# A change to a kernel

A Trainium2 kernel in raw Bass. Each change is traced through the code before it is run; then its result is given, and at the end why.

## The inputs

From the reference program:

~~~python
D_MODEL = 1024
BATCH = 1
SEQ = 512
DEPTH = 2
DEC_BATCH = 8
DEC_SEQ = 16
PAST_LEN = 256
CHUNK = 64
Q_BLOCK = 128
D_PLE = 256
N_HEADS_A = 8
QK_NOPE = 64
QK_ROPE = 32
V_HEAD = 64
KV_LORA = 128
Q_LORA = 256
WIDTH_A = N_HEADS_A * V_HEAD
CONV_CH = D_MODEL // 2
CONV_W = 31
CONV_STATE = CONV_W - 1
D_MIX = WIDTH_A + CONV_CH
D_IN = Q_LORA + KV_LORA + QK_ROPE + WIDTH_A + 2 * CONV_CH + CONV_CH
ROPE_THETA = 10000.0
ATTN_SCALE = (QK_NOPE + QK_ROPE) ** -0.5
EPS = 1e-6
NEG_INF = -1e30
kernel_name = "hymba_mla_conformer_stream_step"
_drawn_inputs = setup_inputs
def setup_inputs(seed: int = 0) -> dict:
    key = jax.random.key(seed)
    ks = jax.random.split(key, 24)
    f32 = jnp.float32
    def nrm(k, shape, scale=1.0):
        return jax.random.normal(k, shape, f32) * scale
    def gain(k, shape):
        return 1.0 + 0.05 * jax.random.normal(k, shape, f32)
    return {
        'x_prompt': nrm(ks[0], (BATCH, SEQ, D_MODEL)),
        'x_sample': nrm(ks[1], (DEC_BATCH, DEC_SEQ, D_MODEL)),
        'cache_ckv': nrm(ks[2], (DEPTH, DEC_BATCH, PAST_LEN, KV_LORA)),
        'cache_krope': nrm(ks[3], (DEPTH, DEC_BATCH, PAST_LEN, QK_ROPE)),
        'state_conv': nrm(ks[4], (DEPTH, DEC_BATCH, CONV_STATE, CONV_CH), 0.5),
        'p_prompt': nrm(ks[5], (DEPTH, BATCH, SEQ, D_PLE)),
        'p_sample': nrm(ks[6], (DEPTH, DEC_BATCH, DEC_SEQ, D_PLE)),
        'ln_in': gain(ks[7], (DEPTH, D_MODEL)),
        'w_in': nrm(ks[8], (DEPTH, D_MODEL, D_IN), D_MODEL ** -0.5),
        'ln_q': gain(ks[9], (DEPTH, Q_LORA)),
        'w_q_b': nrm(ks[10], (DEPTH, Q_LORA, N_HEADS_A * (QK_NOPE + QK_ROPE)), Q_LORA ** -0.5),
        'ln_kv': gain(ks[11], (DEPTH, KV_LORA)),
        'w_kv_b': nrm(ks[12], (DEPTH, KV_LORA, N_HEADS_A * (QK_NOPE + V_HEAD)), KV_LORA ** -0.5),
        'conv_w': nrm(ks[13], (DEPTH, CONV_W, CONV_CH), CONV_W ** -0.5),
        'conv_b': nrm(ks[14], (DEPTH, CONV_CH), 0.01),
        'ln_conv_g': gain(ks[15], (DEPTH, CONV_CH)),
        'ln_conv_b': nrm(ks[16], (DEPTH, CONV_CH), 0.01),
        'ln_out_a': gain(ks[17], (DEPTH, WIDTH_A)),
        'ln_out_c': gain(ks[18], (DEPTH, CONV_CH)),
        'w_out': nrm(ks[19], (DEPTH, D_MIX, D_MODEL), D_MIX ** -0.5),
        'w_pe': nrm(ks[20], (DEPTH, D_PLE, D_MODEL), D_PLE ** -0.5),
        'ln_pg': gain(ks[21], (DEPTH, D_MODEL)),
        'w_pg': nrm(ks[22], (DEPTH, D_MODEL, D_MODEL), D_MODEL ** -0.5),
        'ln_f': gain(ks[23], (D_MODEL,)),
    }
def setup_inputs(seed=0):
    import zlib
    import numpy as np
    out = dict(_drawn_inputs(seed))
    spreads = {}
    factors = {'conv_b': 3.813, 'ln_conv_b': 7.398, 'ln_pg': 5.656}
    for name, (base, spread) in spreads.items():
        noise = np.random.default_rng([zlib.crc32(name.encode()), seed]).standard_normal(out[name].shape)
        drawn = base * np.exp(spread * noise) if base else spread * noise
        out[name] = __import__('jax').numpy.asarray(drawn.astype(out[name].dtype))
    for name, factor in factors.items():
        out[name] = (out[name] * factor).astype(out[name].dtype)
    return out
~~~

## The kernel

This version passes the check below. Parts that the changes do not touch are left out, as marked.

~~~python
from contextlib import ExitStack
import concourse.bass as bass
from concourse import mybir
ALU = mybir.AluOpType
ACT = mybir.ActivationFunctionType
F32 = mybir.dt.float32
F32R = mybir.dt.float32r
I32 = mybir.dt.int32
BF16 = mybir.dt.bfloat16
P = 128
D = 1024
SEQ = 512
DEPTH = 2
NB, NS, PAST = 8, 16, 256
KEYS = PAST + NS
PLE = 256
HEADS, NOPE, ROPE, VH = 8, 64, 32, 64
# ... lines 18 to 24 left out
TILES = SEQ // P + 1
TOK = TILES * P
KT = D // P
# ... lines 28 to 30 left out
NZ = QLORA + LORA + ROPE
MAGIC = float(0x5F3759DF)
BLOCKS = ["u0", "zA", "u1", "ga", "gc", "cv", "pe0", "oa0", "pe1", "oa1", "oc0", "oc1", "pg0", "pg1"]
BLK = {(l, name): l * len(BLOCKS) + i for l in range(DEPTH) for i, name in enumerate(BLOCKS)}
# ... lines 35 to 38 left out
CHUNK = {c: j for j, c in enumerate(CHUNKS)}
PARTS = CHUNKS
PART = {c: i for i, c in enumerate(PARTS)}
PER_LAYER = len(PARTS) // DEPTH
UNITS = HEADS * (SEQ // P)
# ... lines 44 to 46 left out
for _n, _m in [*enumerate([4, 4, 4, 4, 4, 4, 3, 3]), ("prep", 4), *((NB + u, (1, 1, 2, 1)[u % 4]) for u in range(UNITS))]:
    FILL[_n] = HALVES[_next:_next + _m]
# ... lines 49 to 51 left out
for _u in (5, 13, 21):
    del SPLIT_AT[NB + _u]
for _n, _u in enumerate((2, 10, 18)):
    SPLIT_AT[NB + _u] = PART[0, "gc", _n + 1]
# ... lines 56 to 59 left out
TAP_AT = {x: i for i, x in enumerate(TAP_ORDER)}
_left = list(TAP_ORDER)
def _take(n):
    out = _left[:n]
    del _left[:n]
    return out
TAP = {place: _take(n) for place, n in zip(("z5", "z6", "z7", "z8", "z9", "l10", "l11", "q0", "q1", "g13"), (0, 4, 5, 5, 5, 6, 5, 2, 1, 8))}
# ... lines 67 to 73 stand in the diff
def shared_bank_plan():
    order = {"S": [], "T": [], "O": []}
    turn = [0]
    def cyc(*names):
        for n in names:
            order["STO"[turn[0] % 3]].append(n)
# ... lines 80 to 86 left out
    for l in range(DEPTH):
# ... lines 88 to 112 left out
        for u in range(UNITS):
# ... lines 114 to 136 left out
    return {n: (b, i) for b, names in order.items() for i, n in enumerate(names)}
def build(nc, a):
    ctx = ExitStack()
    plan = shared_bank_plan()
    with ctx:
# ... lines 142 to 145 left out
        XHI = sb("XHI", [P, TILES, KT, P], F32R)
        XLO = sb("XLO", [P, TILES, KT, P], F32R)
# ... lines 148 to 151 left out
        PTR = sb("PTR", [P, 2, TOK])
        UX = sb("UX", [P, 2, BLOCKS_16, STATE + NS])
# ... lines 154 to 176 left out
        CKR = sb("CKR", [P, CACHED, P])
# ... lines 178 to 183 left out
        IDENT = sb("IDENT", [P, P])
        ROPET = sb("ROPET", [P, 2, TOK - SEQ])
        ROPEK = sb("ROPEK", [P, TILES, 4, 16])
        MASK = sb("MASK", [P, 512], BF16)
        ZN = sb("ZN", [P, NB, LORA])
        MS = sb("MS", [P, 32])
# ... lines 190 to 195 stand in the diff
        COS8, SIN8 = QH[:, 0, :], OTOK[:, 4, :]
        QROT = [OTOK[:, x, :] for x in range(4)]
        NBIAS = sb("NBIAS", [P, NB + UNITS])
        SUMS = sb("SUMS", [P, NB + UNITS])
        RSUM = sb("RSUM", [P, NB + UNITS])
        SSUM = sb("SSUM", [P, HEADS])
# ... lines 202 to 207 left out
        def sem(name):
            return ctx.enter_context(nc.semaphore(name))
# ... lines 210 to 233 left out
        p_in = sem("p_in")
        p_high = sem("p_high")
        p_low = sem("p_low")
        wq_rot = sem("wq_rot")
        wqr_ready = sem("wqr_ready")
        lnconv_in = sem("lnconv_in")
# ... lines 240 to 245 stand in the diff
        exped = sem("exped")
        sums_out = sem("sums_out")
        sums_in = sem("sums_in")
        uk_cleared = sem("uk_cleared")
        new_rows_in = sem("new_rows_in")
        conv_done = sem("conv_done")
# ... lines 252 to 266 left out
        rope8_in = sem("rope8_in")
        q_rotated = sem("q_rotated")
        q_spilled = sem("q_spilled")
        q_rot_in = [sem(f"q_rot_in{slot}") for slot in range(3)]
        k_second = sem("k_second")
        lnf_in = sem("lnf_in")
# ... lines 273 to 279 stand in the diff
        def fill_wait(eng, name):
            b, i = plan[name]
            if i:
                eng.wait_ge(drained[b], i)
        def fill_inc(ins, name):
            ins.then_inc(filled[plan[name][0]], 1)
        def filled_wait(eng, name):
            b, i = plan[name]
            eng.wait_ge(filled[b], i + 1)
        def drain_inc(ins, name):
            ins.then_inc(drained[plan[name][0]], 1)
        def copied_wait(eng, name):
            b, i = plan[name]
            eng.wait_ge(drained[b], i + 1)
        class Chain:
            def __init__(self, eng, s):
                self.eng, self.s, self.n = eng, s, 0
            def link(self, ins):
# ... lines 298 to 307 stand in the diff
                chain.link(eng.tensor_scalar(dst.bitcast(I32), x.bitcast(I32), -0.5, MAGIC, ALU.mult, ALU.add))
            for k in [x for part in parts for x in ((0,), (1, 2))[part]]:
                chain.link(eng.tensor_tensor(tmp, dst, dst, ALU.mult))
                chain.link(eng.tensor_tensor(tmp, tmp, half, ALU.mult))
                last = eng.scalar_tensor_tensor(out=dst, in0=tmp, scalar=1.5, in1=dst, op0=ALU.add, op1=ALU.mult)
                if k < 2:
                    chain.link(last)
            return last
        AT_LAST = {PART[DEPTH - 1, "pg1", c]: c for c in range(4)}
        def split_place(i, low, k, n):
            if AT_LAST.get(i) == 2:
                return (XHI, XLO)[low][:, 2 * k:2 * k + 2, 0:2, :].rearrange("p t r e -> p t (r e)")
            slot = 0 if AT_LAST.get(i) == 3 else i % SPLIT
            return (WHI, WLO)[low][:, slot, k, 0:n]
        def raw_rows(i, raw, k):
            return raw[:, k, :].rearrange("p (a n) -> p a n", a=2) if AT_LAST.get(i) == 2 else raw[:, k, :]
        def part_used(eng, i):
            l, name, c = PARTS[i]
            if c == parts_of(name) - 1:
                eng.wait_ge(acc_filled[TILES - 1], BLK[l, name] + 1)
            else:
                eng.wait_ge(piece_used, sum(x[2] != parts_of(x[1]) - 1 for x in PARTS[:i + 1]))
# ... lines 330 to 347 left out
        sums_spill = nc.dram_tensor("sums_spill", (P, NB), F32, kind="Internal").ap()
# ... lines 349 to 352 left out
        def raw_wait(eng, j):
            eng.wait_ge(w_loaded[j % RAW], 16 * sum(transfers(x) for x in range(j % RAW, j + 1, RAW)))
        def load_piece(sp, j):
# ... lines 356 to 361 left out
            if name[0] == "u":
                src = a[w][l, 2 * P * c:2 * P * (c + 1), NZ + 512:NZ + 1536]
                src = src.rearrange("(k p) (g n) -> p k g n", p=P, g=2)[:, :, :, col - NZ - 512:col - NZ - 256]
                for k in range(2):
                    sp.dma_start(WR[:, j % RAW, k, :].rearrange("p (g n) -> p g n", g=2),
                                 src[:, k]).then_inc(signal if (j, k) != (0, 0) else w_first, 16)
                return
            c += first_rows(name)
            src = a[w][l, 2 * P * c:2 * P * (c + 1), col:col + n]
            sp.dma_start(WR[:, j % RAW, :, 0:n], src.rearrange("(k p) n -> p k n", p=P)).then_inc(signal, 16)
        def load_rows(eng, l):
            for name, g, n in (("ln_in", G_IN, 8), ("ln_pg", G_PG, 8), ("ln_out_a", G_OUT, 4),
                               ("ln_out_c", G_OUT + 4, 4), ("ln_q", G_Q, 2), ("conv_b", G_CB, 4)):
                eng.dma_start(ROWS[g:g + n, :], a[name][l].rearrange("(k p) -> k p", p=P)).then_inc(
                    gain_in if name == "ln_in" else rows_in, 16)
        def load_taps(eng, l):
            eng.dma_start(VT[0:TAPS, 1024:1536], a["conv_w"][l]).then_inc(taps_in, 16)
        def load_state(eng, l):
            eng.dma_start(VT[0:120, 0:1024].rearrange("p (a c) -> p a c", a=2),
                          a["state_conv"][l].rearrange("(a b) j c -> (b j) a c", a=2)).then_inc(state_in, 16)
        def load_wkv(eng, l):
            for x in range(2):
                src = a["w_kv_b"][l].rearrange("r (h x e) -> r x h e", x=2, h=HEADS)[:, x]
                eng.dma_start(WKV[:, x, :, :], src).then_inc(wkv_in, 16)
        def load_wq(eng, l):
            for k in range(2):
                src = a["w_q_b"][l, P * k:P * (k + 1), :].rearrange("p (g x e) -> p x g e", g=HEADS // 2, x=2)
                eng.dma_start(WQ[:, k, :, 128:224], src[:, 1]).then_inc(wq_in, 16)
                eng.dma_start(WQ[:, k, :, 64:128], src[:, 0, :, 0:NOPE]).then_inc(wq_in, 16)
                eng.dma_start(WQ[:, k, :, 0:ROPE], src[:, 0, :, NOPE:]).then_inc(wq_in, 16)
        def load_lnkv(eng, l):
            eng.dma_start(LNKV[:, :], a["ln_kv"][l].unsqueeze(0).to_broadcast([P, LORA])).then_inc(lnkv_in, 16)
        def load_cache(pool, l, s):
            slot = s % CACHED
            src = a["cache_ckv"][l, s]
            pool.dma_start(CKV[:, slot, :, :], src.rearrange("(j p) r -> p j r", p=P)).then_inc(cache_in[slot], 16)
            src = a["cache_krope"][l, s].rearrange("(j p) r -> p j r", p=P)
            dst = CKR[:, slot, :].rearrange("p (j k r) -> p k j r", j=2, k=2)
            for k in range(2):
                pool.dma_start(dst[:, k], src).then_inc(cache_in[slot], 16)
        def sync_layer(sp, l):
# ... lines 403 to 409 left out
            if l == 0:
                for t, g in FIRST_X:
                    cols = slice(512 * g, 512 * (g + 1))
# ... lines 413 to 422 left out
            if l:
                for t in range(TILES):
                    sp.wait_ge(h_done, H_DONE * (l - 1) + TILES + t + 1)
# ... lines 426 to 436 left out
            for j in range(first_j + RAW + 2, ya_turned):
                piece(j)
                if j == first_j + RAW + 2:
                    copied_wait(sp, (l, "p2"))
                    for x, row in ((COS8, NOPE), (SIN8, P - 16)):
                        src = a["c_ropet"][row:row + 16, 0:SEQ].unsqueeze(0).to_broadcast([HEADS, 16, SEQ])
                        sp.dma_start(x, src).then_inc(rope8_in, 16)
            if l:
                sp.wait_ge(spilled, 16 * TILES)
            def residual(half, t):
                cols = slice(512 * half, 512 * (half + 1))
                filled_wait(sp, (l, ("y", t, half)))
                sp.wait_ge(squares, SQUARES * l + 15 + TILES * half + t + 1)
# ... lines 450 to 467 left out
        def sync_end(sp):
            for t in range(TILES):
                for half in range(2):
                    sp.wait_ge(y_ready[half], t + 1)
                dst = a["y_prompt"][0, P * t:P * (t + 1), :] if t < 4 else a["y_sample"].rearrange("b s d -> (b s) d")
                sp.dma_start(dst, H[:, t, :]).then_inc(y_stored, 16)
            sp.wait_ge(y_stored, 16 * TILES)
        def tensor_layer(pe, l):
# ... lines 476 to 481 left out
            def turn_rows(to):
                fill_wait(pe, (to, "gain"))
                pe.wait_ge(rows_in, ROWS_IN * (to + 1))
                pe.wait_ge(gain_in, 16 * (to + 1))
                fill_inc(flip(bank((to, "gain"))[:, 0:30], ROWS[:, :]), (to, "gain"))
            def flip_half(name, src):
# ... lines 488 to 490 left out
                for j in range(4):
                    last = flip(out[:, j, :], src[:, P * (4 * g + j):P * (4 * g + j + 1)])
# ... lines 493 to 514 left out
            def turn_embeddings():
                pe.wait_ge(p_in, 32 * (l + 1))
                for g in range(3):
                    name = f"p{g}"
                    fill_wait(pe, (l, name))
                    for j, t in enumerate(range(2 * g, min(2 * g + 2, TILES))):
# ... lines 521 to 523 left out
            def quantum(name, c, t, ks=(0, 1)):
# ... lines 525 to 531 left out
                for k in ks:
                    row = 2 * (c + first_x(name)) + k
                    hi, lo = XHI[:, t, row, :], XLO[:, t, row, :]
# ... lines 535 to 559 left out
            def turn_u(c, parts=(0, 1)):
                for part in parts:
# ... lines 562 to 564 left out
                    pe.wait_ge(gated, GATES * l + TILES * (c // 2) + tiles[-1] + 1)
# ... lines 566 to 593 left out
            else:
                for t in range(TILES):
                    copied_wait(pe, (l, ("x", t, 0)))
                    quantum("u0", 0, t)
                    pe.wait_ge(h_done, H_DONE * (l - 1) + TILES + t + 1)
# ... lines 599 to 658 left out
            def filler(n, halves=slice(None)):
# ... lines 660 to 675 left out
            def flip_probs(n, w):
                name = ("p", n)
                fill_wait(pe, (l, name))
                for j, end in enumerate(range(P, w + P, P)):
# ... lines 680 to 692 left out
            def sample_scores(s):
# ... lines 694 to 699 left out
                own = slice(NS * s, NS * s + KEYS)
# ... lines 701 to 775 left out
            filler(0, slice(0, 2))
            for s in range(NB):
                if s < NB - 1:
                    sample_scores(s + 1)
                if s:
                    filler(s, slice(0, 1))
# ... lines 782 to 787 left out
                if s == NB - 1:
                    keys(0)
                    filler(s, slice(1, 2))
                    queries(0)
                    value_rows(1)
                    filler(s, slice(2, None))
                else:
                    if s in (2, 3):
                        filler(s, slice(1, 2))
                        rotated_queries(s - 2)
                    filler(s, slice(2 if s in (0, 2, 3) else 1, None))
                if s == 1:
                    turn_u(2, (s,))
                pe.wait_ge(exped, EXPS * l + s + 1)
                flip_probs(s, KEYS)
            scores(0)
            filler("prep", slice(0, 3))
            sample_values(NB - 1)
            value_rows(2)
            filler("prep", slice(3, None))
            turn_u(3, (1, 0))
            for u in range(UNITS):
                h, i = divmod(u, 4)
                if u < UNITS - 1:
# ... lines 812 to 814 left out
                filler(NB + u, slice(0, 1))
# ... lines 816 to 821 left out
                filler(NB + u, slice(1, None))
                for t in CONV_OUT.get(u, ())[1:]:
                    turn_conv(t)
                if u == UNITS - 1:
# ... lines 826 to 828 left out
                pe.wait_ge(exped, EXPS * l + NB + u + 1)
                flip_probs(NB + u, P * (i + 1))
            pe.wait_ge(p_low, 2 * (l + 1))
            quantum("pe0", 0, 0)
            values(UNITS - 1)
# ... lines 834 to 840 left out
            for c in range(2):
                for t in range(TILES):
                    copied_wait(pe, (l, ("y", t, 0)))
                    quantum("oa0", c, t)
# ... lines 845 to 881 left out
            for c in range(4):
                for t in range(TILES):
                    quantum("pg1", c, t)
                    if c == 2:
                        pe.wait_ge(h_done, H_DONE * l + t + 1)
# ... lines 887 to 889 left out
        def scalar_layer(act, l, th, n_sq):
# ... lines 891 to 893 left out
            def mean_square(src, col, n, scale=1.0):
                if n_sq[0]:
                    act.wait_ge(squares, n_sq[0])
                n_sq[0] += 1
                av(JUNK[:, 0:src.shape[-1]], src, ACT.Square, scale=scale * n ** -0.5,
                   accum_out=MS[:, col:col + 1]).then_inc(squares, 1)
            def copy(out, in_, scale=None):
                return av(out, in_, ACT.Copy) if scale is None else av(out, in_, ACT.Copy, scale=scale)
            def quad(name):
                return bank((l, name))[:, :].rearrange("p (j t) -> p j t", t=P)
            def high(i):
                j, raw = raw_slot(i)
                if i:
                    raw_wait(act, j)
                if AT_LAST.get(i) == 3:
                    part_used(act, i - 3)
                elif i >= SPLIT and AT_LAST.get(i) != 2:
                    part_used(act, i - SPLIT)
                for k in range(2):
                    if i == 0:
                        act.wait_ge((w_first, w_loaded[0])[k], 16)
                    if AT_LAST.get(i) == 2:
                        act.wait_ge(rows_left, 2 * k + 2)
                    last = copy(split_place(i, 0, k, width(PARTS[i][1])), raw_rows(i, raw, k), gain_column(i, k))
                    if (i, k) == (0, 0):
                        last.then_inc(first_hi, 1)
                last.then_inc(hi_ready, 1)
            def high_half(name):
                _, (_, t, g) = name
                filled_wait(act, name)
                src = bank(name)[:, :].rearrange("p (j t) -> p j t", t=P)
                copy(XHI[:, t, 4 * g:4 * g + 4, :], src).then_inc(half_hi, 1)
            if l == 0:
                for t, g in FIRST_X:
                    high_half((l, ("x", t, g)))
                    if (t, g) == (0, 0):
                        copied_wait(act, (0, "gain_in"))
                        high(0)
                    if (t, g) == (2, 0):
                        high(1)
                    if (t, g) == (1, 1):
                        high(2)
# ... lines 936 to 939 left out
            else:
                high(first_i + 1)
                for t in range(TILES):
                    high_half((l, ("x", t, 1)))
                for t in range(TILES):
                    act.wait_ge(h_done, H_DONE * (l - 1) + TILES + t + 1)
                    mean_square(H[:, t, :], t, D)
                    if t == 1:
                        high(first_i + 2)
# ... lines 949 to 953 left out
            for g in range(2):
                name = f"st{g}"
                filled_wait(act, (l, name))
                blocks = slice(BLOCKS_16 - NB + 4 * g, BLOCKS_16 - NB + 4 * g + 4)
# ... lines 958 to 962 left out
            high(first_i + 3)
            for g in range(3):
# ... lines 965 to 967 left out
                for k in range(2):
                    src = bank((l, name))[:, 0:2 * P * m].rearrange("p (t k e) -> p k t e", k=2, e=P)[:, k]
                    out = copy(PTR[:, k, 2 * P * g:2 * P * g + P * m].rearrange("p (t e) -> p t e", e=P), src)
# ... lines 971 to 985 left out
            def leave(part, copy_out):
                high(part)
                for t in range(TILES):
                    copy_out(t)
                    if t == 1:
                        high(part + 1)
# ... lines 992 to 1001 left out
            def turned_u_out(c, parts=(0, 1)):
# ... lines 1003 to 1006 left out
                for part in parts:
# ... lines 1008 to 1013 left out
                    if part == 0:
                        src = bank((l, name))[:, :].rearrange("p (n j) -> p n j", j=NS)
                        copy(ux[:, 0:n, STATE:], src)
                        copy(ux[:, 1:n, STATE - NS:STATE], src[:, 0:n - 1, :])
                        out = copy(ux[:, 2:n, 0:STATE - NS], src[:, 0:n - 2, 2 * NS - STATE:])
# ... lines 1019 to 1021 left out
            def first_tap(c):
# ... lines 1023 to 1029 left out
                src = UX[:, c % 2, :, 0:NS].rearrange("p (t b) j -> p t b j", t=TILES)
                av(out, src, ACT.Identity, scale=CWT[:, c, 0:1], bias=GT[:, l, G_CB + c:G_CB + c + 1]).then_inc(conv_begun, 1)
            def latent_out(t):
                act.wait_ge(acc_filled[t], BLK[l, "zA"] + 1)
                copy(Z[:, t, 0:NZ], acc[t][:, 0:NZ], RS[:, t:t + 1]).then_inc(acc_drained[t], 1)
            act.wait_ge(rstd_ready, RSTDS * l + 1)
# ... lines 1036 to 1039 left out
            high(first_i + 6)
            first_tap(0)
            turned_u_out(1)
            high(first_i + 7)
# ... lines 1044 to 1051 left out
            high(first_i + 10)
            act.wait_ge(rstd_ready, RSTDS * l + 2)
            for t in range(TILES):
                copy(Z[:, t, 0:QLORA], Z[:, t, 0:QLORA], RS[:, 5 + t:6 + t]).then_inc(cq_scaled, 1)
            for t in range(TILES):
                name = ("small", t)
                filled_wait(act, (l, name))
                cols = slice(P * t, P * (t + 1))
# ... lines 1060 to 1068 left out
                if t == 1:
                    high(first_i + 11)
# ... lines 1071 to 1077 left out
            def split_high(n):
                if n in SPLIT_AT:
                    high(first_i + SPLIT_AT[n])
# ... lines 1081 to 1098 left out
            def cache_out(s):
                name = ("c", s)
                filled_wait(act, (l, name))
                at = NS * s
                copy(CTK[:, 0, at:at + PAST], bank((l, name))[:, 0:PAST])
                for j in range(2):
                    out = copy(CTK[NOPE:P, 1, at + P * j:at + P * (j + 1)], quad(name)[NOPE * j:NOPE * (j + 1), 2, :])
# ... lines 1106 to 1156 left out
            def embeddings_high():
                part_used(act, PART[l, "gc", 2])
                for k in range(2):
                    copy(XHI[:, :, 4 + k, :], PTR[:, k, :].rearrange("p (t e) -> p t e", e=P)).then_inc(p_high, 1)
            def v_tanh_out(t):
                k = th[0]
                th[0] += 1
                act.wait_ge(gated, k - 1)
                act.wait_ge(ln_done, TILES * l + t + 1)
                av(TH[:, k % 2, :], VT[:, 512 * t:512 * (t + 1)], ACT.Tanh, scale=0.5).then_inc(v_tanh, 1)
            probs(NB, P)
            sample_out(NB - 1)
            value_rows_out(2)
            turned_u_out(3, (1, 0))
            probs_out(NB, 1)
# ... lines 1172 to 1178 stand in the diff
                if u < UNITS - 1:
                    probs(NB + u + 1, P * ((i + 1) % 4 + 1))
                if u == 2:
                    value_rows_out(3)
                if i == 2 and h in (1, 3, 5):
                    queries_out(h + 1)
# ... lines 1185 to 1208 left out
            high(first_i + 22)
            high_half((l, ("y", 3, 0)))
            ya_square(2)
            high_half((l, ("y", 4, 0)))
            ya_square(3)
            ya_square(4)
            v_tanh_out(0)
# ... lines 1216 to 1232 stand in the diff
                    high(first_i + 26)
            for i in range(27, 30):
                high(first_i + i)
            part_used(act, PART[l, "oa1", 1])
            for t in range(TILES):
                high_half((l, ("h", t, 0)))
            high(first_i + 30)
            part_used(act, PART[l, "oc1", 1])
            for t in range(TILES):
                high_half((l, ("h", t, 1)))
                if t == 1:
                    high(first_i + 31)
            high(first_i + 32)
            for t in range(TILES):
# ... lines 1247 to 1253 stand in the diff
            leave(first_i + 34, lambda t: pg_out(0, t))
            if last:
                for t in range(TILES):
                    act.wait_ge(h_done, H_DONE * l + t + 1)
                    mean_square(H[:, t, 0:512], t, D, 0.5 ** 0.5)
                    if t == 1:
                        high(first_i + 36)
                        high(first_i + 37)
            else:
                high(first_i + 36)
                high(first_i + 37)
# ... lines 1265 to 1268 left out
                high(first_i + 38)
            def scaled(t):
                act.wait_ge(rstd_ready, RSTDS * DEPTH + t + 1)
                act.wait_ge(lnf_applied, t + 1)
                copy(H[:, t, 0:512], H[:, t, 0:512], RS[:, t:t + 1]).then_inc(y_ready[0], 1)
            for t in range(TILES):
                pg_out(1, t)
                if last:
                    if t:
                        scaled(t - 1)
                    act.wait_ge(h_done, H_DONE * l + TILES + t + 1)
# ... lines 1280 to 1282 left out
        def vector_layer(dve, l, chain, halves, k_th):
            tt, stt = nc.vector.tensor_tensor, nc.vector.scalar_tensor_tensor
# ... lines 1285 to 1293 left out
            def low(i):
                _, raw = raw_slot(i)
                if i:
                    dve.wait_ge(hi_ready, i + 1)
                for k in range(2):
                    if i == 0:
                        dve.wait_ge((first_hi, hi_ready)[k], 1)
                    n = width(PARTS[i][1])
                    if gain_column(i, k) is None:
                        out = tt(split_place(i, 1, k, n), raw[:, k, :], split_place(i, 0, k, n).bitcast(F32), ALU.subtract)
                        continue
                    out = stt(out=split_place(i, 1, k, n), in0=raw_rows(i, raw, k), scalar=gain_column(i, k),
                              in1=split_place(i, 0, k, n).bitcast(F32), op0=ALU.mult, op1=ALU.subtract)
                    if (i, k) == (0, 0):
                        out.then_inc(first_lo, 1)
                out.then_inc(split_ready, 1)
            def low_half(name):
# ... lines 1311 to 1313 left out
                src = bank(name)[:, :].rearrange("p (j t) -> p j t", t=P)
                drain_inc(tt(XLO[:, t, 4 * g:4 * g + 4, :], src, XHI[:, t, 4 * g:4 * g + 4, :].bitcast(F32),
                             ALU.subtract), name)
            if l == 0:
# ... lines 1318 to 1320 left out
                for t, g in FIRST_X:
                    low_half((l, ("x", t, g)))
                    if (t, g) == (0, 0):
                        low(0)
                    if (t, g) == (2, 0):
                        low(1)
                    if (t, g) == (4, 0):
                        gains(0)
                    if (t, g) == (1, 1):
                        low(2)
            else:
                low(first_i + 1)
                for t in range(TILES):
                    low_half((l, ("x", t, 1)))
                low(first_i + 2)
            filled_wait(dve, (l, "taps"))
            drain_inc(nc.vector.tensor_copy(CWT[:, :, :], bank((l, "taps"))[:, 0:4 * TAPS].rearrange("p (c k) -> p c k", c=4)), (l, "taps"))
            dve.wait_ge(squares, SQUARES * l + 5)
            chain.link(rsqrt(dve, chain, MS[:, 0:5], RS[:, 0:5], 5))
            nc.vector.tensor_scalar(HR[:, 0:5], RS[:, 0:5], 0.5, None, ALU.mult).then_inc(rstd_ready, 1)
            for i in (3, 4):
                low(first_i + i)
            def gate(out, other, ready, value):
# ... lines 1344 to 1346 left out
                return stt(out=out, in0=TH[:, k % 2, :], scalar=1.0, in1=other, op0=ALU.add, op1=ALU.mult)
            def gated_u(half):
                for t in range(TILES):
# ... lines 1350 to 1352 left out
                    stt(out=u, in0=TH[:, k_th[0] % 2, 0:256], scalar=1.0, in1=u, op0=ALU.add,
                        op1=ALU.mult).then_inc(gated, 1)
                    k_th[0] += 1
                    if t == 1:
                        low(first_i + 5 + 8 * half)
            def taps(place):
                for c, k in place if isinstance(place, list) else TAP[place]:
                    w = CWT[:, c, k:k + 1]
                    out = VTv[:, :, c, :].rearrange("p t (b j) -> p t b j", j=NS)
                    src = UX[:, c % 2, :, k:k + NS].rearrange("p (t b) j -> p t b j", t=TILES)
# ... lines 1363 to 1366 left out
                    stt(out=out, in0=src, scalar=w, in1=out, op0=ALU.mult, op1=ALU.add).then_inc(conv_done, 1)
# ... lines 1368 to 1370 left out
            low(first_i + 6)
            taps("z6")
            low(first_i + 7)
            taps("z7")
            low(first_i + 8)
            taps("z8")
            low(first_i + 9)
            taps("z9")
            dve.wait_ge(squares, SQUARES * l + 15)
            rsqrt(dve, chain, MS[:, 5:15], RS[:, 5:15], 10).then_inc(rstd_ready, 1)
            dve.wait_ge(rstd_ready, RSTDS * l + 2)
# ... lines 1382 to 1384 left out
            for t in range(TILES):
                lat = Z[:, t, QLORA:QLORA + LORA]
                stt(out=lat, in0=lat, scalar=RS[:, 10 + t:11 + t], in1=LNKV[:, :], op0=ALU.mult, op1=ALU.mult)
            kr = Z[:, :, NZ - ROPE:NZ].rearrange("p t (a e) -> p t a e", a=2)
            tt(KRA[:, :, :, :], kr, ROPEK[:, :, 0:2, :], ALU.mult)
            tt(KRB[:, :, 0, :], kr[:, :, 1, :], ROPEK[:, :, 2, :], ALU.mult)
            chain.link(tt(KRB[:, :, 1, :], kr[:, :, 0, :], ROPEK[:, :, 3, :], ALU.mult))
            kr2 = Z[:, :, NZ:NZ + ROPE].rearrange("p t (a e) -> p t a e", a=2)
            tt(kr2, KRA[:, :, :, :], KRB[:, :, :, :], ALU.add)
            tt(kr, KRA[:, :, :, :], KRB[:, :, :, :], ALU.add).then_inc(latents_ready, 1)
            low(first_i + 10)
            taps("l10")
            low(first_i + 11)
            taps("l11")
            for g in range(2):
                taps(f"q{g}")
                if g == 1:
                    low(first_i + 12)
# ... lines 1403 to 1407 left out
                at = slice(2 * g, 2 * g + 2)
                nc.vector.tensor_copy(heads[0:NOPE, 0, at], new[NOPE:P, 0])
                tt(heads[NOPE:P, 0, at], new[0:NOPE, 0], rope[0:NOPE, 1], ALU.mult)
                drain_inc(tt(heads[:, 1, at], new[:, 1], rope[:, 0], ALU.mult), (l, name))
            gated_u(1)
            taps("g13")
            def mask(n, w, add):
                name = ("s", n)
                filled_wait(dve, (l, name))
                drain_inc(nc.vector.tensor_tensor_reduce(SB[:, n % 2, 0:w], bank((l, name))[:, 0:w], add, -SCALE, 3e38,
                                                         ALU.add, ALU.min, NBIAS[:, n:n + 1]), (l, name))
            def split_low(n):
                if n in SPLIT_AT:
                    low(first_i + SPLIT_AT[n])
# ... lines 1422 to 1433 left out
            def rotate_queries(half):
# ... lines 1435 to 1439 left out
                tt(QROT[half], x, COS8, ALU.mult).then_inc(q_rotated, 1)
                if half == 0:
                    drain_inc(tt(QROT[3], x, SIN8, ALU.mult), (l, name))
                else:
                    drain_inc(stt(out=QROT[2], in0=x, scalar=-1.0, in1=SIN8, op0=ALU.mult, op1=ALU.mult), (l, name))
# ... lines 1445 to 1464 left out
            def head_out(h):
                name = ("oh", h)
                n = NB + 4 * h
                dve.wait_ge(exped, EXPS * l + n + 4)
                chain.link(nc.vector.reciprocal(RSUM[:, n:n + 4], SUMS[:, n:n + 4]))
                filled_wait(dve, (l, name))
                own = quad(name)[:, :, VH * (h % 2):VH * (h % 2 + 1)]
                drain_inc(tt(OTOK[:, 0:4, VH * h:VH * (h + 1)], own,
                             RSUM[:, n:n + 4].unsqueeze(2).to_broadcast([P, 4, VH]), ALU.mult), (l, name))
            def sample_heads_out():
                dve.wait_ge(sums_in, 16 * NB * (l + 1))
                chain.link(nc.vector.reciprocal(SSUM[:, :], SSUM[:, :]))
                filled_wait(dve, (l, "oa"))
                drain_inc(tt(OTOK[:, TILES - 1, :].rearrange("p (h e) -> p h e", e=VH),
                             bank((l, "oa"))[:, :].rearrange("p (h e) -> p h e", e=VH),
                             SSUM[:, :].unsqueeze(2).to_broadcast([P, HEADS, VH]), ALU.mult), (l, "oa"))
            def normed(t):
                v = VT[:, 512 * t:512 * (t + 1)]
                chain.link(stt(out=v, in0=v, scalar=MV[:, t, 0:1], in1=LCG, op0=ALU.subtract, op1=ALU.mult))
                stt(out=v, in0=v, scalar=RSV[:, t:t + 1], in1=LCB, op0=ALU.mult, op1=ALU.add).then_inc(ln_done, 1)
# ... lines 1485 to 1487 left out
            def norm_of_conv():
# ... lines 1489 to 1491 left out
                chain.link(out)
                rsqrt(dve, chain, MV[:, :, 1], RSV[:, :], TILES, (0,))
            def norm_of_conv_end():
                rsqrt(dve, chain, MV[:, :, 1], RSV[:, :], TILES, (1,)).then_inc(rstd_ready, 1)
                dve.wait_ge(rstd_ready, RSTDS * l + 3)
# ... lines 1497 to 1499 left out
            for u in range(UNITS):
                h, i = divmod(u, 4)
                if u < UNITS - 1:
# ... lines 1503 to 1507 left out
                if i == 0 and h:
                    head_out(h - 1)
                if i == 3 and h in (0, 2, 4):
                    second_keys_out(h + 2)
                if u:
                    filler_gate(NB + u - 1)
# ... lines 1514 to 1519 stand in the diff
            head_out(HEADS - 1)
            copied_wait(dve, (l, ("oh", HEADS - 1)))
            copied_wait(dve, (l, "oa"))
            dve.wait_ge(gated, GATES * l + 4 * TILES)
            for t in range(TILES):
                y = Y[:, t, 0:512]
                tt(y, y, OTOK[:, t, :], ALU.mult).then_inc(ya_ready, 1)
            def conv_gate(t):
                v = VT[:, 512 * t:512 * (t + 1)]
                gate(v, v, v_tanh, TILES * l + t + 1).then_inc(gated, 1)
                dve.wait_ge(gated, GATES * l + 4 * TILES + t + 1)
                y = Y[:, t, 512:1024]
                stt(out=y, in0=v, scalar=0.5, in1=y, op0=ALU.mult, op1=ALU.mult).then_inc(yc_ready, 1)
            low_half((l, ("y", 0, 0)))
            norm_of_conv()
            low_half((l, ("y", 1, 0)))
            low_half((l, ("y", 2, 0)))
            norm_of_conv_end()
            low(first_i + 22)
            low_half((l, ("y", 3, 0)))
            normed(0)
            low_half((l, ("y", 4, 0)))
# ... lines 1542 to 1572 stand in the diff
                    low(first_i + 26)
                if t > 1:
                    onto_residual("oa1", t - 2)
            onto_residual("oa1", 3)
            onto_residual("oa1", 4)
            low(first_i + 27)
            low(first_i + 28)
            for t in range(TILES):
                onto_residual("oc0", t)
                if t == 3:
                    low(first_i + 29)
# ... lines 1584 to 1587 left out
            low(first_i + 30)
            for t in range(TILES):
                onto_residual("oc1", t)
            for t in range(TILES):
                low_half((l, ("h", t, 1)))
                if t == 1:
                    low(first_i + 31)
            low(first_i + 32)
            low(first_i + 33)
            dve.wait_ge(squares, SQUARES * l + 30)
            chain.link(rsqrt(dve, chain, MS[:, 25:30], RS[:, 25:30], 5))
            nc.vector.tensor_scalar(HR[:, 0:5], RS[:, 25:30], 0.5, None, ALU.mult).then_inc(rstd_ready, 1)
            low(first_i + 34)
            def gate_embedding(half, t):
                emb = EMB[half][t]
                gate(emb, emb, acc_drained[t], BLK[l, f"pg{half}"] + 1).then_inc(gated, 1)
                if half == 0 and t == (3 if last else 1):
                    low(first_i + 35)
                if last and (half, t) == (0, TILES - 1):
                    low(first_i + 36)
                dve.wait_ge(gated, GATES * l + (5 + half) * TILES + t + 1)
                hh = H[:, t, 512 * half:512 * (half + 1)]
                stt(out=hh, in0=emb, scalar=0.5, in1=hh, op0=ALU.mult, op1=ALU.add).then_inc(h_done, 1)
            for t in range(TILES):
                gate_embedding(0, t)
            if last:
                low(first_i + 37)
                dve.wait_ge(lnf_in, 16)
                for t in range(TILES):
                    dve.wait_ge(squares, SQUARES * DEPTH + t + 1)
                    hh = H[:, t, 0:512]
                    tt(hh, hh, LNF[:, 0:512], ALU.mult).then_inc(lnf_applied, 1)
            else:
                low(first_i + 36)
                low(first_i + 37)
# ... lines 1623 to 1625 left out
                low(first_i + 38)
            def rstd_of_tile(t):
                ts = nc.vector.tensor_scalar
                y, x, tmp = RS[:, t:t + 1], NR[:, 0, t:t + 1], NR[:, 1, t:t + 1]
                dve.wait_ge(squares, SQUARES * DEPTH + TILES + t + 1)
                chain.link(tt(x, MS[:, t:t + 1], MS[:, 5 + t:6 + t], ALU.subtract))
                chain.link(ts(y.bitcast(I32), x.bitcast(I32), -0.5, MAGIC - 2.0 ** 22 - 2.0 ** 30, ALU.mult, ALU.add))
                for k in range(3):
                    chain.link(ts(tmp, y, y, x, ALU.mult, ALU.mult))
                    out = stt(out=y, in0=tmp, scalar=1.5, in1=y, op0=ALU.add, op1=ALU.mult)
                    if k < 2:
                        chain.link(out)
                out.then_inc(rstd_ready, 1)
            def scaled(t):
                dve.wait_ge(rstd_ready, RSTDS * DEPTH + t + 1)
                hh = H[:, t, 512:1024]
                stt(out=hh, in0=hh, scalar=RS[:, t:t + 1], in1=LNF[:, 512:1024], op0=ALU.mult,
                    op1=ALU.mult).then_inc(y_ready[1], 1)
            if last:
                chain.link(nc.vector.tensor_scalar(MS[:, 0:5], MS[:, 0:5], -1.0, -0.5 * EPS, ALU.mult, ALU.add))
# ... lines 1646 to 1653 left out
        def pool_start(pool):
# ... lines 1655 to 1657 left out
            nc.gpsimd.affine_select(IDENT[:, :], IDENT[:, :], [[-1, P]], ALU.not_equal, 1.0, base=0,
                                    channel_multiplier=1).then_inc(ident_set, 1)
            nc.gpsimd.memset(UX[:, :, 0, 0:STATE], 0.0).then_inc(const_set, 1)
            nc.gpsimd.memset(UX[:, :, 1, 0:STATE - NS], 0.0).then_inc(const_set, 1)
            nc.gpsimd.memset(CTK[0:NOPE, 1, :], 0.0).then_inc(const_set, 1)
            nc.gpsimd.memset(MASK[:, :], 0.0).then_inc(const_set, 1)
# ... lines 1664 to 1670 stand in the diff
                pool.wait_ge(state_in, 16)
            for s in range(CACHED):
                load_cache(pool, l, s)
            pool.dma_start(a["new_conv_sample"][l, :, 0:STATE - NS, :],
                           a["state_conv"][l, :, NS:STATE, :]).then_inc(states_stored, 16)
            if l:
# ... lines 1677 to 1688 left out
            pool.wait_ge(gated, GATES * l + 2 * TILES)
# ... lines 1690 to 1708 left out
            pool.wait_ge(exped, EXPS * l + NB)
            pool.dma_start(sums_spill[:, :], SUMS[:, 0:NB]).then_inc(sums_out, 16)
            pool.wait_ge(sums_out, 16 * (l + 1))
            src = sums_spill.rearrange("(h t) s -> s t h", t=NS)
            for s in range(NB):
                pool.dma_start(SSUM[NS * s:NS * (s + 1), :], src[s], allow_slow_non_contiguous=True).then_inc(sums_in, 16)
# ... lines 1715 to 1727 stand in the diff
            pool.wait_ge(states_stored, 16 * DEPTH)
        with nc.Block() as block:
            @block.sync
            def _(sp):
                for l in range(DEPTH):
                    sync_layer(sp, l)
# ... lines 1734 to 1744 left out
                    scalar_layer(act, l, th, n_sq)
            @block.vector
            def _(dve):
                chain, halves, k_th = Chain(dve, dve_chain), [0], [0]
                for l in range(DEPTH):
                    vector_layer(dve, l, chain, halves, k_th)
# ... lines 1751 to 1758 stand in the diff
        "w_out", "w_pe", "ln_pg", "w_pg", "ln_f"]
_OUTS = [("y_prompt", (1, SEQ, D)), ("y_sample", (NB, NS, D)),
         ("new_ckv_prompt", (DEPTH, 1, SEQ, LORA)), ("new_krope_prompt", (DEPTH, 1, SEQ, ROPE)),
         ("new_conv_prompt", (DEPTH, 1, STATE, CH)),
         ("new_ckv_sample", (DEPTH, NB, NS, LORA)), ("new_krope_sample", (DEPTH, NB, NS, ROPE)),
         ("new_conv_sample", (DEPTH, NB, STATE, CH))]
# ... lines 1765 to 1767 left out
    half = ROPE // 2
# ... lines 1769 to 1798 left out
~~~

## The check

Each version is built for the chip and then run in the instruction-level simulator with its race detector on. The run must end, and the outputs must be finite and agree with the reference within bounds. A version can fail by a data race, a semaphore race, a deadlock, NaN or inf, wrong values, a read of memory that it has not written, or a refusal by the build. The simulator fills memory that was never written with NaN and refuses most reads of bytes that still belong to an earlier tile.

## Change 1, to the kernel above

~~~diff
--- before.py
+++ after.py
@@ -67,7 +67,7 @@
 for _n in range(NB):
     TAP[_n] = _take((4, 4, 3, 4, 5, 5, 4, 4)[_n])
 TAP["turn"] = _take(2)
-for _u, _m in enumerate((1, 1, 1, 3, 1, 1, 4, 2, 1, 2, 0, 2, 1, 1, 4, 2, 1, 2, 0, 2, 1, 1, 4, 1, 1, 1, 1, 2)):
+for _u, _m in enumerate((1, 1, 1, 3, 1, 1, 4, 2, 1, 2, 0, 2, 1, 1, 4, 2, 1, 2, 0, 2, 1, 1, 4, 1, 0, 2, 1, 2)):
     TAP[NB + _u] = _take(_m)
 assert not _left
 CONV_OUT = {UNITS - 3: (0, 1), UNITS - 2: (2, 3), UNITS - 1: (4,)}
@@ -190,6 +190,7 @@
         RS = sb("RS", [P, 32])
         HR = sb("HR", [P, 8])
         NR = sb("NR", [P, 3, 16])
+        NRP = NR[:, :, 10:16]
         RSV = sb("RSV", [P, TILES])
         KRA = SB[:, 0, 0:32 * TILES].rearrange("p (t a e) -> p t a e", t=TILES, a=2)
         KRB = SB[:, 1, 0:32 * TILES].rearrange("p (t a e) -> p t a e", t=TILES, a=2)
@@ -240,6 +241,8 @@
         cache_in = [sem(f"cache_in{i}") for i in range(CACHED)]
         squares = sem("squares")
         rstd_ready = sem("rstd_ready")
+        y_rstd = sem("y_rstd")
+        pool_chain = sem("pool_chain")
         cq_scaled = sem("cq_scaled")
         latents_ready = sem("latents_ready")
         gated = sem("gated")
@@ -273,7 +276,7 @@
         lnf_applied = sem("lnf_applied")
         y_ready = [sem(f"y_ready{half}") for half in range(2)]
         y_stored = sem("y_stored")
-        ROWS_IN, SQUARES, RSTDS, GATES, EXPS, H_DONE = 80, 30, 6, 35, NB + UNITS, 2 * TILES
+        ROWS_IN, SQUARES, RSTDS, GATES, EXPS, H_DONE = 80, 30, 4, 35, NB + UNITS, 2 * TILES
         CONVS, U_STORED, LATENTS_STORED = len(TAP_ORDER), 16 * (1 + NB), 64
         def bank(name):
             return shared[plan[name][0]]
@@ -298,10 +301,10 @@
                 self.n += 1
                 ins.then_inc(self.s, 1)
                 self.eng.wait_ge(self.s, self.n)
-        def rsqrt(eng, chain, src, dst, n, parts=(0, 1)):
-            half = NR[:, 0, 0:n]
-            tmp = NR[:, 1, 0:n]
-            x = NR[:, 2, 0:n]
+        def rsqrt(eng, chain, src, dst, n, parts=(0, 1), tmps=NR):
+            half = tmps[:, 0, 0:n]
+            tmp = tmps[:, 1, 0:n]
+            x = tmps[:, 2, 0:n]
             if 0 in parts:
                 chain.link(eng.tensor_scalar(x, src, EPS, None, ALU.add))
                 chain.link(eng.tensor_scalar(half, x, -0.5, None, ALU.mult))
@@ -1172,7 +1175,7 @@
             for u in range(UNITS):
                 h, i = divmod(u, 4)
                 split_high(NB + u)
-                if u == 22:
+                if u == 21:
                     embeddings_high()
                 if u in (28, 30):
                     high(first_i + 20 + (u - 28) // 2)
@@ -1216,17 +1219,15 @@
             v_tanh_out(1)
             high(first_i + 23)
             v_tanh_out(2)
+            high(first_i + 24)
             v_tanh_out(3)
             for t in range(TILES):
                 embedding_out(1, t)
-                if t == 0:
-                    high(first_i + 24)
-                if t == 1:
-                    v_tanh_out(4)
+            high(first_i + 25)
+            v_tanh_out(4)
             for t in range(TILES):
                 act.wait_ge(yc_ready, TILES * l + t + 1)
                 mean_square(Y[:, t, 512:1024], 20 + t, 512)
-            high(first_i + 25)
             for t in range(TILES):
                 high_half((l, ("y", t, 1)))
                 if t == 0:
@@ -1247,7 +1248,7 @@
                 act.wait_ge(acc_drained[t], BLK[l, "oc1"] + 1)
                 mean_square(H[:, t, :], 25 + t, D)
             high(first_i + 33)
-            act.wait_ge(rstd_ready, RSTDS * l + 6)
+            act.wait_ge(rstd_ready, RSTDS * l + 4)
             def pg_out(half, t):
                 act.wait_ge(acc_filled[t], BLK[l, f"pg{half}"] + 1)
                 tanh_acc(t, HR[:, t:t + 1])
@@ -1514,6 +1515,11 @@
                 taps(TAP.get(NB + u, [])[early:])
                 if u >= 30:
                     low(first_i + u - 10)
+                if u in (29, 30):
+                    k = u - 29
+                    dve.wait_ge(p_high, 2 * l + k + 1)
+                    tt(XLO[:, :, 4 + k, :], PTR[:, k, :].rearrange("p (t e) -> p t e", e=P),
+                       XHI[:, :, 4 + k, :].bitcast(F32), ALU.subtract).then_inc(p_low, 1)
                 for t in CONV_OUT.get(u, ()):
                     conv_stats(t)
             sample_heads_out()
@@ -1542,31 +1548,29 @@
             normed(1)
             conv_gate(0)
             normed(2)
-            def norm_of_y(group):
-                at = slice(15 + TILES * group, 20 + TILES * group)
-                dve.wait_ge(squares, SQUARES * l + at.stop)
-                rsqrt(dve, chain, MS[:, at], RS[:, at], TILES).then_inc(rstd_ready, 1)
-                dve.wait_ge(rstd_ready, RSTDS * l + 4 + group)
             def onto_residual(name, t):
                 half, group = int(name[2]), int(name[1] == "c")
                 dve.wait_ge(acc_filled[t], BLK[l, name] + 1)
+                dve.wait_ge(y_rstd, 2 * l + group + 1)
                 if not group:
                     dve.wait_ge(h_in[half][t], 16 * (l + 1))
                 hh = H[:, t, 512 * half:512 * (half + 1)]
                 rs = RS[:, 15 + TILES * group + t:16 + TILES * group + t]
                 stt(out=hh, in0=acc[t][:, :], scalar=rs, in1=hh, op0=ALU.mult, op1=ALU.add).then_inc(acc_drained[t], 1)
-            norm_of_y(0)
             low(first_i + 23)
-            for t in range(TILES):
-                onto_residual("oa0", t)
-                if t in (1, 2):
-                    conv_gate(t)
-                    normed(t + 2)
+            onto_residual("oa0", 0)
+            onto_residual("oa0", 1)
+            normed(3)
+            onto_residual("oa0", 2)
+            conv_gate(1)
+            onto_residual("oa0", 3)
             low(first_i + 24)
+            onto_residual("oa0", 4)
+            conv_gate(2)
+            normed(4)
             conv_gate(3)
+            low(first_i + 25)
             conv_gate(4)
-            low(first_i + 25)
-            norm_of_y(1)
             for t in range(TILES):
                 low_half((l, ("y", t, 1)))
                 if t == 0:
@@ -1664,7 +1668,7 @@
             nc.gpsimd.memset(ZN[:, :, :], 0.0).then_inc(const_set, 1)
             pool.wait_ge(const_set, 5)
             nc.gpsimd.memset(MASK[0:P // 2, 512 - P // 2:512], NEG).then_inc(const_set, 1)
-        def pool_layer(pool, l):
+        def pool_layer(pool, l, chain):
             if l:
                 filled_wait(pool, (l - 1, ("oh", HEADS - 1)))
             else:
@@ -1715,13 +1719,15 @@
             for h in range(3, HEADS):
                 filled_wait(pool, (l, ("s", NB + 4 * (h - 3) + 3)))
                 rotated(h)
-            for k in range(2):
-                pool.wait_ge(p_high, 2 * l + k + 1)
-                nc.gpsimd.tensor_tensor(XLO[:, :, 4 + k, :], PTR[:, k, :].rearrange("p (t e) -> p t e", e=P),
-                                        XHI[:, :, 4 + k, :].bitcast(F32), ALU.subtract).then_inc(p_low, 1)
+            def norm_of_y(group):
+                at = slice(15 + TILES * group, 20 + TILES * group)
+                pool.wait_ge(squares, SQUARES * l + at.stop)
+                rsqrt(pool, chain, MS[:, at], RS[:, at], TILES, tmps=NRP).then_inc(y_rstd, 1)
             filled_wait(pool, (l, "oa"))
             pool.dma_start(LCG, a["ln_conv_g"][l].unsqueeze(0).to_broadcast([P, CH])).then_inc(lnconv_in, 16)
             pool.dma_start(LCB, a["ln_conv_b"][l].unsqueeze(0).to_broadcast([P, CH])).then_inc(lnconv_in, 16)
+            norm_of_y(0)
+            norm_of_y(1)
         def pool_end(pool):
             pool.wait_ge(latents_stored, LATENTS_STORED * DEPTH)
             pool.wait_ge(u_stored, U_STORED * DEPTH)
@@ -1751,8 +1757,9 @@
             @block.gpsimd
             def _(pool):
                 pool_start(pool)
+                chain = Chain(pool, pool_chain)
                 for l in range(DEPTH):
-                    pool_layer(pool, l)
+                    pool_layer(pool, l, chain)
                 pool_end(pool)
 _INS = ["x_prompt", "x_sample", "cache_ckv", "cache_krope", "state_conv", "p_prompt", "p_sample", "ln_in", "w_in",
         "ln_q", "w_q_b", "ln_kv", "w_kv_b", "conv_w", "conv_b", "ln_conv_g", "ln_conv_b", "ln_out_a", "ln_out_c",
~~~

### Trace

1. The hunks, in order.
 - Taps: the list for units 24 and 25 goes from 1, 1 to 0, 2.
 - `NRP = NR[:, :, 10:16]` is a new view of SBUF scratch.
 - New semaphores `y_rstd` and `pool_chain`.
 - `RSTDS` goes from 6 to 4.
 - `rsqrt` takes `tmps`.
 - Scalar: `embeddings_high()` moves from u 22 to u 21.
 - Scalar: `high(first_i + 24)` and `high(first_i + 25)` move, and so does `v_tanh_out(4)`.
 - Scalar: the `rstd_ready` wait goes from +6 to +4.
 - Vector: the two XLO subtractions arrive at u 29 and 30 (`p_high`, `p_low`, PTR, XHI, XLO).
 - Vector: `norm_of_y` goes; `onto_residual` waits on `y_rstd`; the oa0, `normed` and `conv_gate` calls are reordered.
 - Pool: it loses the subtractions, gains `norm_of_y(0)` and `norm_of_y(1)`, and gets a `Chain`.

2. Taps. Both lists hold the same total (1+1 = 0+2), so `assert not _left` holds, and `_take` keeps the order of `TAP_ORDER`. One tap runs one unit later, at u 25, well before `CONV_OUT` at u 29. `taps(TAP.get(NB + u, [])[early:])` accepts an empty list.

3. Does `NRP` collide with the Vector engine's scratch? The largest Vector call is `rsqrt(dve, chain, MS[:, 5:15], RS[:, 5:15], 10)`, columns 0 to 9. Pool uses n = 5, columns 10 to 14 of each of the three rows. `rstd_of_tile` uses columns 0 to 4. The bytes are disjoint.

4. `rstd_ready` counts. Remaining increments per layer: `HR` after MS 0:5 (1), the ten-wide `rsqrt` (2), `norm_of_conv_end` (3), `HR` after MS 25:30 (4). Waits: 4l+1, 4l+2, 4l+3, and Scalar's 4l+4. The end waits `RSTDS * DEPTH + t + 1` = 9 to 13 follow eight increments from two layers. The count agrees.

5. Pool `rsqrt`. Operands MS, RS and NR are SBUF, so the Trainium skill's rule (GPSIMD engine page) that GpSimd has no PSUM access is met. Every step but the last is linked: x, half, seed, then tmp, tmp and dst for k = 0 and 1. The last dst increments `y_rstd`. Each read after a write inside one call therefore sits behind a `pool_chain` wait, which also covers that page's warning about consecutive Pool instructions. The operators are those Vector ran; the Trainium skill does not list `scalar_tensor_tensor` for this engine, so a refusal there stays a small residue.

6. Removed wait: the old `norm_of_y` waited for its own last result. Does group 1 on Pool disturb group 0's last instruction? That instruction reads tmp (row 1) and writes RS 15:20. Group 1 first writes x and half, which earlier linked instructions had finished reading, then RS 20:25. Its first write of tmp follows three linked Pool instructions. Each core handles its own partitions in its own order, so once the `pool_chain` waits on those linked instructions are met, group 0's last product is complete too, and tmp can be rewritten. Closed.

7. Who orders RS for its readers? Pool increments `y_rstd` twice per layer; `onto_residual` waits for 2l+1 (oa) or 2l+2 (oc) before reading columns 15 to 24. Layer 1: 3 and 4. Pool reads MS behind `squares` at 30l+20 and 30l+25, and Scalar's accumulations are serialised by `act.wait_ge(squares, n_sq[0])`. In layer 1, MS and RS are rewritten only after layer 0's residuals are consumed.

8. XLO on Vector. k = 0 at u 29 waits for `p_high` 2l+1, k = 1 at u 30 for 2l+2. Scalar increments after each XHI copy, itself after `part_used(act, PART[l, "gc", 2])`, so PE has left rows 4 and 5 of both XHI and XLO. PTR was written by Scalar earlier. `p_low` gains two per layer; PE waits for 2(l+1). The operands are three SBUF tensors of equal shape [128, 5, 128].

9. Can u 21 deadlock? Scalar calls `embeddings_high()` before `probs(NB + 22)`, while PE's iteration 22 ends on `exped` NB+23, which that call supplies. So gc,2 cannot be left to PE's filler of a unit after 22. If unit 0 began gc, the part would take units 16 to 23 and this would hang. The order of `HALVES` is left out, but the printed numbers constrain it. Samples 0 to 7 take 4·6 + 3·2 = 30 halves, which is three parts of ten (five tiles, two k). "prep" then starts gc,0 with four halves, and units 0 to 4 take 1+1+2+1+1 = 6, so gc,1 begins at u 5. Units 5 to 12 take 10, so gc,2 begins at u 13; units 13 to 20 take 10, so gc,3 begins at u 21.

10. Those starts match the deleted keys `(5, 13, 21)` exactly, so the reading holds: gc,2 ends in filler 20. PE reaches that in iteration 20, before the wait on `exped` NB+21, which Scalar's iteration 19 supplies. Scalar at u 21 can pass. The hang suspected in step 9 fails on this.

11. The reordered tail. `v_tanh_out(t)` waits for `gated` 35l+19+t and `ln_done` 5l+t+1.
 - t = 2 needs `conv_gate(0)` and `normed(2)`; both precede `low(23)`.
 - `low(23)` needs `high(23)`, issued after `v_tanh_out(1)`.
 - oa0 0 needs `y_rstd`, from `squares` 20, done before `v_tanh_out(0)`.
 - `conv_gate(1)` follows `normed(3)` and needs tanh 1.
 - `high(24)` comes before `v_tanh_out(3)`. It needs an earlier part's release, at most the end of oa0 on PE, whose inputs `low(22)` and `low_half` of y 4 were already issued. `low(24)` then passes.

12. Continued. oa0 4 releases the last accumulator for pe1, so `embedding_out(1, t)` runs. `conv_gate(3)` needs tanh 3, which needs `conv_gate(1)`. `low(25)` needs `high(25)`, after the five embeddings. `v_tanh_out(4)` needs `conv_gate(2)` and `normed(4)`, both before `low(25)`. `conv_gate(4)` then completes, the squares reach 25, and Pool serves group 1. No cycle appears. The place of piece 25's load on the sync queue is left out; loads run several pieces ahead.

13. TH slots: k alternates, and a slot is rewritten only after `gated` k-1, so its previous reader has finished. `high` and `low` still run 22, 23, 24, 25, 26.

14. Pool now stays in layer 0 until `squares` 25 before layer 1's loads. Apart from group 1's `y_rstd`, nothing printed in layer 0 after that point needs Pool. The LCG and LCB loads are issued before the norms and still follow `filled_wait(pool, (l, "oa"))`.

15. Weighing. The riskiest new access is Scalar's earlier write of XHI rows 4 and 5 with its wait at u 21. `part_used(act, PART[l, "gc", 2])` guards the data, and the fill counts place that release at u 20. The tail order closes by hand. Residual risk lies in hidden load order and operand rules on Pool. The forecast is a pass.

Verdict before the run: it passes the check (chance of passing: 77 in 100).

### Result

The version was refused by the build.

~~~text
ValueError: I-8538: Engine Pool is invalid for TensorScalarPtr instruction. Must be DVE. A scalar_tensor_tensor runs only on the Vector engine (DVE), and the compiler refuses the program. Use nc.vector.scalar_tensor_tensor
  line 1762, in _: pool_layer(pool, l, chain)
  line 1729, in pool_layer: norm_of_y(0)
  line 1725, in norm_of_y: rsqrt(pool, chain, MS[:, at], RS[:, at], TILES, tmps=NRP).then_inc(y_rstd, 1)
  line 315, in rsqrt: last = eng.scalar_tensor_tensor(out=dst, in0=tmp, scalar=1.5, in1=dst, op0=ALU.add, op1=ALU.mult)
~~~

## Trying a fix

Step 5 named this residue: I-8538 at line 315 refuses `rsqrt`'s `scalar_tensor_tensor` on Pool, reached from `norm_of_y(0)` at line 1729. Pool needs the same `(tmp + 1.5) * dst` in two linked, permitted instructions; splitting inside `rsqrt` also covers `norm_of_y(1)` and leaves Vector's calls alone.

~~~diff
--- before.py
+++ after.py
@@ -313,5 +313,9 @@
                 chain.link(eng.tensor_tensor(tmp, dst, dst, ALU.mult))
                 chain.link(eng.tensor_tensor(tmp, tmp, half, ALU.mult))
-                last = eng.scalar_tensor_tensor(out=dst, in0=tmp, scalar=1.5, in1=dst, op0=ALU.add, op1=ALU.mult)
+                if tmps is NR:
+                    last = eng.scalar_tensor_tensor(out=dst, in0=tmp, scalar=1.5, in1=dst, op0=ALU.add, op1=ALU.mult)
+                else:
+                    chain.link(eng.tensor_scalar(tmp, tmp, 1.5, None, ALU.add))
+                    last = eng.tensor_tensor(dst, tmp, dst, ALU.mult)
                 if k < 2:
                     chain.link(last)
~~~

Pool now uses only `tensor_scalar` and `tensor_tensor`, and the added link orders the sum before the product. `Chain` counts its own increments, and the product still carries the single `y_rstd` increment per group. Vector keeps its instruction because its `tmps` is `NR`. The remaining risks are the int32 seed on Pool, the unlinked last product of group 0, and a hang in the reordered tail. None is evident, so a pass is likely. Chance of passing: 82 in 100.

The patched version failed with a data race.

~~~text
RaceCondition: Serialization hazard (Pool instruction with Q7 core 4 writing SBUF partitions 64-79 then Pool instruction with Q7 core 0 writing SBUF partitions 64-79): the earlier instruction is Pool instruction #119 and engine Pool is only synchronized with Pool instructions through #118 when the current instruction issues; two Q7 cores both reading, or both writing, the same 16 SBUF partitions at the same time can corrupt data and hang the Pool engine (seen on trn2 hardware). Make the Pool engine wait for the earlier instruction's completion before it issues the current one.
Earlier instruction:
I-8586 :  PL TensorTensor wait:S[pool_chain]>=28 out=[dt.float32@RS_set+20:[[32, 128], [1, 5]]] in=[dt.float32@NR_set+26:[[48, 128], [1, 5]], dt.float32@RS_set+20:[[32, 128], [1, 5]]] op=AluOpType.mult  update:S[y_rstd]++1
Current instruction:
[cut]
~~~

### A second try, on top of the first

The first fault is gone: both Pool norms built, and the race that it hid now shows. Each `rsqrt` makes 14 links: three before the iterations, then 4 + 4 + 3. Two calls make 28, so the printed #119, writing `RS_set+20` with `y_rstd`, is the unlinked last product of layer 0's `norm_of_y(1)`. Pool is synchronized only through #118. The current instruction, cut, writes partitions 64-79 with core 0, so its operand likely starts at partition 64; #119 starts at 0 and uses core 4 there. The change dropped the old norm's wait for its own result when it moved the norm to Pool, and step 6 closed that by assuming fixed cores. Pool has to wait for each group's `y_rstd`. Inside `norm_of_y`, one wait covers both groups and both layers.

~~~diff
--- before.py
+++ after.py
@@ -1728,4 +1728,5 @@
                 pool.wait_ge(squares, SQUARES * l + at.stop)
                 rsqrt(pool, chain, MS[:, at], RS[:, at], TILES, tmps=NRP).then_inc(y_rstd, 1)
+                pool.wait_ge(y_rstd, 2 * l + group + 1)
             filled_wait(pool, (l, "oa"))
             pool.dma_start(LCG, a["ln_conv_g"][l].unsqueeze(0).to_broadcast([P, CH])).then_inc(lnconv_in, 16)
~~~

Counts 1 and 2 in layer 0, then 3 and 4 in layer 1, are each produced by the product just before the wait, so the wait cannot deadlock. Every later Pool instruction then issues after both norms have finished, whichever partition it starts from. The Vector waits on `y_rstd` keep their counts. What remains is a fault in layer 1 or in the reordered tail that this race hid, or wrong values from the int32 seed on Pool. Chance of passing: 85 in 100.

The patched version passed the check.

The patched version passed the check and was not run on a chip. The two patches together cure both faults: the first removes the refused instruction, and the wait after group 1 closes the reported race. The wait after group 0 was not tested alone; group 1's instructions use the same start partition, so it may be more order than needed. Step 6 closed the removed wait only for group 0's last product, so it did not cover #119. The current instruction's start partition was a marked guess: the report cuts that instruction, and the Pool compute code of layer 1 before its norms is left out.

## Why change 1 failed

Two rules decide the case. The build's message gives the first: a `scalar_tensor_tensor` runs only on the Vector engine. The printed `rsqrt` calls of the passing kernel give `dve` as the engine.

The race report gives the second: Pool must wait for an instruction to complete before it issues one in which another Q7 core accesses the same 16 partitions, where both read or, as here, both write. Cores are counted from the operand's start partition, so queue order does not keep one core per partition.

On a chip. The build refuses this version, so no program exists and nothing reaches a chip.

The trace in hindsight. Step 5 reached the right instruction, then took "The operators are those Vector ran" as near proof that Pool accepts them. Its operand check covered memory only: SBUF against PSUM.

The printed code gave a warning. `rsqrt` takes `eng`, yet its printed callers before the change pass only `dve`, and the other printed uses are bound to `nc.vector.scalar_tensor_tensor`. No printed Pool line used that instruction, whereas the removed Pool block used `nc.gpsimd.tensor_tensor`. The new instruction kind on Pool deserved to be the riskiest item. Step 15 gave that place to Scalar's XHI write under `embeddings_high()` and left "operand rules on Pool" as a residue.

The trace missed the second fault. Step 6 saw that the wait for the norm's own result was gone, but compared group 0's last product only with group 1, whose operands start at the same partition. Its "Each core handles its own partitions in its own order" does not carry over to an instruction with another start partition. Nothing compared group 1's last product with the Pool work that follows it. Step 5's claim that the links also cover the warning about consecutive Pool instructions holds only inside one call, since the last product is not linked.

The counts in steps 2, 4, 9 and 10 hold on recount.

To carry over. When a change passes a different engine to a helper written in terms of `eng`, list each instruction the helper issues and check that the new engine accepts that instruction kind. On Pool, also check that the helper's last instruction is waited for before one with another start partition touches the same partitions.
